# A change to a kernel

A Trainium2 kernel in raw Bass. Each change is traced through the code before it is run; then its result is given, and at the end why.

## The inputs

From the reference program:

~~~python
D_MODEL = 1024
BATCH = 1
SEQ = 256
DEPTH = 2
HEAD_DIM = 64
RWKV_DIM = 3 * D_MODEL // 8
CONV_DIM = D_MODEL // 4
ATTN_DIM = D_MODEL - RWKV_DIM - CONV_DIM
RWKV_HEADS = RWKV_DIM // HEAD_DIM
CONV_GROUPS = CONV_DIM // HEAD_DIM
ATTN_HEADS = ATTN_DIM // HEAD_DIM
DECAY_LORA = 32
ICLR_LORA = 32
VRES_LORA = 16
GATE_LORA = 64
RWKV_IN = 3 * RWKV_DIM + DECAY_LORA + ICLR_LORA + GATE_LORA
CONV_IN = 3 * CONV_DIM
ATTN_IN = 3 * ATTN_DIM
N_IN = RWKV_IN + CONV_IN + ATTN_IN
CONV_WIDTH = 3
DILATED_PATTERNS = ((128, 1), (512, 4), (2048, 16))
ATTN_BLOCK = 128
DIL_SPAN = ATTN_BLOCK * 16
ROPE_THETA = 10000.0
D_FF = 3584
N_EXPERTS = 8
TOP_K = 2
MOE_BLOCK = 128
N_DENSE = (DEPTH + 1) // 2
N_MOE = DEPTH // 2
NORM_EPS = 1e-6
GN_EPS = 64e-5
kernel_name = 'hybrid_rwkv7_shortconv_dilatedattn_moe'
~~~

The reference program's inputs, by name, type and shape:

~~~text
x: float32 [1, 256, 1024]
mix_norm: float32 [2, 1024]
w_in: float32 [2, 1024, 3200]
tshift_mu: float32 [2, 1280]
vres_w_in: float32 [1, 1024, 16]
vres_mu: float32 [1, 16]
vres_v0: float32 [1, 384]
vres_v2: float32 [1, 16, 384]
decay_w0: float32 [2, 384]
decay_w2: float32 [2, 32, 384]
iclr_a0: float32 [2, 384]
iclr_a2: float32 [2, 32, 384]
gate_g2: float32 [2, 64, 384]
k_k: float32 [2, 384]
k_a: float32 [2, 384]
r_k: float32 [2, 6, 64]
ln_x_w: float32 [2, 384]
ln_x_b: float32 [2, 384]
conv_w: float32 [2, 3, 256]
conv_out_norm: float32 [2, 4, 64]
q_norm: float32 [2, 64]
k_norm: float32 [2, 64]
attn_out_norm: float32 [2, 6, 64]
w_o: float32 [2, 1024, 1024]
ffn_norm: float32 [2, 1024]
dense_wg: float32 [1, 1024, 3584]
dense_wu: float32 [1, 1024, 3584]
dense_wd: float32 [1, 3584, 1024]
router: float32 [1, 1024, 8]
moe_wg: float32 [1, 8, 1024, 3584]
moe_wu: float32 [1, 8, 1024, 3584]
moe_wd: float32 [1, 8, 3584, 1024]
~~~

## The kernel

This version passes the check below. Parts that the changes do not touch are left out, as marked.

~~~python
from contextlib import ExitStack
import numpy as np
import concourse.bass as bass
from concourse import mybir
F32 = mybir.dt.float32
F32R = mybir.dt.float32r
I32 = mybir.dt.int32
U32 = mybir.dt.uint32
U8 = mybir.dt.uint8
ALU = mybir.AluOpType
ACT = mybir.ActivationFunctionType
AX = mybir.AxisListType
P = 128
# ... lines 14 to 17 left out
RW = 384
NRT = RW // P
HEADS = 6
HD = 64
# ... lines 22 to 25 left out
C = 64
NC = T // C
# ... lines 28 to 58 left out
        at, n = CONST_COLS[name]
# ... lines 60 to 98 left out
    for lev in range(6):
# ... lines 100 to 104 left out
def decoder_trunk(nc, x, consts, masks, params, lora, vres_v2, w_in, w_o, dense_wg, dense_wu, dense_wd,
                  router, gains, moe_wg, moe_wu, moe_wd, h_rows, out):
    with ExitStack() as ctx:
        def sem(name):
            return ctx.enter_context(nc.semaphore(name))
        ring = ctx.enter_context(nc.sbuf_tensor("ring", [P, SLOTS, HALF], F32))
        ARENA = 26220
        arena = ctx.enter_context(nc.sbuf_tensor("arena", [P, ARENA], F32))
        mask8 = ctx.enter_context(nc.sbuf_tensor("mask8", [P, 12 * C], U8))
# ... lines 114 to 127 left out
        psum = ctx.enter_context(nc.psum_tensor("bank", [P, 8, 512], F32))
        bank = [psum[:, b, :] for b in range(8)]
# ... lines 130 to 135 left out
            def take(self, n):
                a = self.at
                self.at += n
                assert self.at <= self.size, (self.at, self.size)
                return self.ap[:, a:a + n]
        keep = Region(arena[:, :], ARENA)
# ... lines 142 to 147 left out
        hT = keep.take(KT * T).rearrange("p (k t) -> p k t", k=KT)
        small = keep.take(320)
        rms, eps, gn_eps = small[:, 300:302], small[:, 302:303], small[:, 303:304]
        conv_rms = small[:, 304:312]
        x_sums, root_of = small[:, 312:314], small[:, 314:315]
        top_gap = small[:, 160:162]
        phase = keep.at
        pT = keep.take(22 * T).rearrange("p (k t) -> p k t", k=22)
        v_att = keep.take(2 * RW).rearrange("p (b n) -> p b n", b=2)
        v_first = keep.take(NRT * T).rearrange("p (i t) -> p i t", i=NRT)
# ... lines 158 to 164 stand in the diff
        tok_all = keep.take(4 * RW)
        lora_in = keep.take(T)
        pv = keep.take(T)
        state = arena[:, keep.at - 2 * T:keep.at - 2 * T + NRT * HD].rearrange("p (i v) -> p i v", i=NRT)
        head_rn = keep.take(T)
        sq_qk = keep.take(6 * T).rearrange("p (k t) -> p k t", k=6)
        o_tok = sq_qk.rearrange("p k t -> p (k t)")[:, 0:2 * RW].rearrange("p (b h d) -> p b h d", b=2, h=HEADS)
        o_sq = sq_qk.rearrange("p k t -> p (k t)")[:, 2 * RW:4 * RW].rearrange("p (b h d) -> p b h d", b=2, h=HEADS)
        probs = [keep.take(3 * P) for _ in range(2)]
# ... lines 174 to 180 stand in the diff
        lt = over.take(ALL)
        lv = over.take(ALL)
        p1 = over.take(ALL)
        extra = Region(spare[:, :], EXTRA)
        tok_a = extra.take(2 * RW)
        tok_v = extra.take(2 * RW)
        ta_t = extra.take(NRT * T).rearrange("p (i t) -> p i t", i=NRT)
# ... lines 188 to 191 left out
        tok_k = hT.rearrange("p k t -> p (k t)")[:, 0:2 * RW]
# ... lines 193 to 218 left out
        def const(name, rows=P):
            at, n = CONST_COLS[name]
            return cst[0:rows, at:at + n]
# ... lines 222 to 224 left out
        def spread(ap, n):
            return ap.rearrange("p (a m) -> p a m", a=1).to_broadcast([ap.shape[0], n, ap.shape[1]])
# ... lines 227 to 236 left out
        def token_block(ap, h, c):
            q = c % 2 * C
            at = c // 2 * RW + h * HD
            return ap[q:q + C, at:at + HD]
        def feature_block(ap, h, c):
            e = h % 2 * HD
# ... lines 243 to 248 stand in the diff
        ones = const("ones")
        selin = const("selin").rearrange("p (t m) -> p t m", t=6)
        selout = const("selout", SEL_GROUPS[0] * SEL_STEP).rearrange("p (t m) -> p t m", t=6)
        lmask = mask8[:, :].rearrange("p (a l m) -> p a l m", a=2, l=6)
        eye = const("eye")
# ... lines 254 to 286 left out
        unit_kept = sem("unit_kept")
# ... lines 288 to 306 left out
        rope_ready = sem("rope_ready")
        inv_init = sem("inv_init")
        bonus_biased = sem("bonus_biased")
# ... lines 310 to 318 stand in the diff
        tt_done = sem("tt_done")
        inv_ready = sem("inv_ready")
        invt_ready = sem("invt_ready")
# ... lines 322 to 327 left out
        u_done = sem("u_done")
        u_ready = sem("u_ready")
        yc_done = sem("yc_done")
# ... lines 331 to 403 left out
        N_UNITS = (26, 27)
        UNIT0 = (0, 26)
        LORAS = (3, 4)
        LORA0 = (0, 3)
        def units(l):
            got = []
            for place, ch in enumerate(CHUNKS):
                mine = [("cm", n) for n in range(4 * ch, 4 * ch + 4) if n < 22]
# ... lines 412 to 415 left out
                got += [(place, *m, i == 0, i == len(mine) - 1) for i, m in enumerate(mine)]
            return got
# ... lines 418 to 424 stand in the diff
               for l in range(L) for i, ch in enumerate(SPLIT_IN)}
        WO0 = [l * 4 * (len(SPLIT_IN) + 2 + 3 * NJ) + 4 * len(SPLIT_IN) for l in range(L)]
# ... lines 427 to 431 left out
        def bank_place(l, u):
            place = units(l)[u][0]
            i = u - min(v for v, w in enumerate(units(l)) if w[0] == place)
# ... lines 435 to 441 left out
        def kept(l, kind, n):
            return UNIT0[l] + [u[1:3] for u in units(l)].index((kind, n)) + 1
# ... lines 444 to 462 left out
        slot_of, count_of, before = [], [], []
# ... lines 464 to 479 left out
        PIECES_E = 2 * PER_E
        e_count = [16 * (filled[e_slot[i]] + i // SLOTS + 1) for i in range(PER_E)]
        e_before = [user[e_slot[i]] for i in range(SLOTS)]
        place_of = {key: i for i, key in enumerate(ORDER)}
# ... lines 484 to 487 left out
        SUM_BANKS = (7, 5, 3, 5)
        WO_BANKS = (0, 1, 6, 7)
        TURN_AT = 2
        ROWS_BANKS = ((2, 3), (4, 0))
        TURN_BANKS = (2, 3, 4, 5)
        WARM = 5
        N_INPUTS = 4
        block = ctx.enter_context(nc.Block())
        @block.sync
        def _(sp):
# ... lines 498 to 500 left out
            def fetch(kind, slot, w, j, hf):
# ... lines 502 to 504 left out
                lo, hi = CW * j, min(CW * (j + 1), w.shape[1])
# ... lines 506 to 530 left out
            def moe_pass(p):
# ... lines 532 to 543 left out
                with sp.Fori(0, NE - 1) as e:
                    done = e * PIECES_E + 2 * base
                    for i in range(AHEAD, PER_E + AHEAD):
                        sp.wait_ge(lo_ready, done + 2 * (i - SLOTS + 1))
# ... lines 548 to 557 left out
        def _(pool):
# ... lines 559 to 563 left out
            def convolution(l):
                pool.wait_ge(unit_kept, UNIT0[l] + N_UNITS[l])
# ... lines 566 to 578 left out
            pool.wait_ge(params_in, 16)
            pool.wait_ge(consts_in, 16)
            for l in range(L):
# ... lines 582 to 589 stand in the diff
                pool.wait_ge(tt_done, 10 * l + 10)
                pool.memset(y_cross[0:C, 0:RW], 0.0).then_inc(yc_zero, 1)
            def moe_pass(p):
# ... lines 593 to 632 left out
        def _(pe):
            def mm(out_, lhsT, rhs, start=True, stop=True):
                return pe.matmul(out_, lhsT, rhs, start=start, stop=stop)
# ... lines 636 to 702 left out
            def project(l, place, kind, n, first, final, u):
# ... lines 704 to 710 left out
                b, _, seen = bank_place(l, u)
                if seen:
                    pe.wait_ge(unit_kept, UNIT0[l] + seen)
# ... lines 714 to 733 left out
            def project_together(l, ch, mine, us0, hooks):
                for q in range(PIECES):
                    pe.wait_ge(lo_ready, IN0[l, ch] + q + 1)
                    if q == 0:
                        seen = max(bank_place(l, us0 + i)[2] for i in range(len(mine)))
                        if seen:
                            pe.wait_ge(unit_kept, UNIT0[l] + seen)
                    for i in range(2):
                        k = 2 * q + i
                        if ch == CHUNKS[0] and k == 0:
                            pe.wait_ge(h_high, KT * 2 * l + 1)
                            for low in range(2):
                                if low:
                                    pe.wait_ge(h_low, KT * 2 * l + 1)
                                for m, (kind, n) in enumerate(mine):
                                    b, at, _ = bank_place(l, us0 + m)
# ... lines 750 to 755 left out
                        for m, (kind, n) in enumerate(mine):
                            b, at, _ = bank_place(l, us0 + m)
# ... lines 758 to 790 left out
                                 skip_group_check=True)
                return last
            def token_major(src, u, b):
                for i in range(NRT):
# ... lines 795 to 811 stand in the diff
                    return [(2 * i + e, c) for c2 in range(2) for i in range(NRT) for c in (2 * c2, 2 * c2 + 1)]
                def times_gram(h, c):
                    return mm(place(0, h, c, c % 2), crossed_block(gram[0], h, c), crossed_block(inv, h, c))
                def step(h, c):
                    return mm(place(6, h, c, (c + h) % 2), block_of(invT, h, c), block_of(lt, h, c))
                def step_turned(h, c):
                    return mm(place(4, h, c, c % 2), block_of(lt, h, c), block_of(invT, h, c))
                def token_products(u, b, lhs, rhs):
                    for h in range(HEADS):
                        for c in (2 * u, 2 * u + 1):
                            q = c % 2 * C
                            last = mm(bank[b][q:q + C, h * HD:(h + 1) * HD], block_of(lhs, h, c),
# ... lines 824 to 871 stand in the diff
                            last = step_turned(h, c)
                            last2 = step(h2, c2)
                        last.then_inc(tt_done, 1)
                        last2.then_inc(ti_done, 1)
                    else:
                        for h, c in blocks(0):
                            last = step_turned(h, c)
                        last.then_inc(tt_done, 1)
                        pe.wait_ge(lt_kept, 10 * l + 2 * lev)
                        pe.wait_ge(invt_ready, 12 * l + 2 * lev)
                    for h, c in blocks(1):
# ... lines 883 to 893 stand in the diff
                    pe.wait_ge(tok_kept, 8 * l + 5 + u)
                    token_major(bT, u, 6 + u)
                times_v(l, 4)
                pe.wait_ge(invt_ready, 12 * l + 12)
                for u in range(2):
                    pe.wait_ge(lv_kept, 2 * l + u + 1)
                    token_products(u, 4 + u, invT, lv).then_inc(p1_done, 1)
                pe.wait_ge(lv_kept, 2 * l + 2)
                for u in range(2):
                    for h in range(HEADS):
# ... lines 904 to 915 left out
                def outputs(chunks, lhs, rhs, first):
                    for h in range(HEADS):
# ... lines 918 to 920 left out
                                             token_block(rhs, h, c), start=first and h == 0, stop=not first,
                                             skip_group_check=True)
# ... lines 923 to 929 stand in the diff
                                      feature_block(src, h, c), state[e:e + HD, i, :])
                        last.then_inc(done, 1)
                pe.wait_ge(p1_kept, 2 * l + 1)
                pe.wait_ge(tok_kept, 8 * l + 8)
# ... lines 934 to 939 stand in the diff
                from_state(1)
                state_terms(1, tok_k, tok_v, True, False)
# ... lines 942 to 948 stand in the diff
                from_state(2)
                state_terms(2, tok_k, tok_v, True, False)
# ... lines 951 to 956 left out
                outputs((2, 3), gram[3], tok_v, True)
                spread_conv(l)
                pe.wait_ge(u_ready, 3 * l + 3)
                outputs((2, 3), gram[2], u_tok, False).then_inc(y_done, 1)
# ... lines 961 to 975 left out
            def spread_conv(l):
                pe.wait_ge(conv_ready, l + 1)
                pe.wait_ge(o_ready, HEADS * l + HEADS)
# ... lines 979 to 985 left out
            def scores(l, h):
                qT, kT = pT[:, 16:19, :], pT[:, 19:22, :]
                a = HEADS * l + h
                r = slice(h % 2 * HD, h % 2 * HD + HD)
                if h == 0:
                    pe.wait_ge(rope_ready, l + 1)
                else:
                    pe.wait_ge(sc_read, a)
                mm(bank[2][:, 0:P], qT[r, h // 2, 0:P], kT[r, h // 2, 0:P])
                last = mm(bank[2][:, P:3 * P], qT[r, h // 2, P:T], kT[r, h // 2, :])
                if h == HEADS - 1:
                    pe.wait_ge(conv_squared, l + 1)
                    for b in range(2):
                        for t in range(2):
                            at = 3 * P + b * 4 + t * 2
                            last = mm(bank[2][:, at:at + 2], conv_sq[t][:, b * P:(b + 1) * P],
                                      const("selin").rearrange("p (t r) -> p t r", t=6)[:, 0, 0:2])
                last.then_inc(sc_done, 1)
# ... lines 1004 to 1011 left out
            def times_v(l, h):
# ... lines 1013 to 1017 left out
                mm(bank[3][:, 448:512], probs_t[:, 2 * P:3 * P], v_att[:, 1, cols], False, True).then_inc(pv_done, 1)
# ... lines 1019 to 1033 left out
            def turn_output(l):
                pe.wait_ge(on_ready, l + 1)
                pe.wait_ge(o_ready, HEADS * l + HEADS)
# ... lines 1037 to 1042 left out
            for l in range(L):
# ... lines 1044 to 1066 left out
                for u, unit in enumerate(us):
# ... lines 1068 to 1078 left out
                    if at == ("cm", 7):
# ... lines 1080 to 1082 left out
                    if at == ("cm", 13):
                        head_spread(2 * l + 1, 3, (5, 6))
                    if at == ("cm", 14):
                        pe.wait_ge(bonus_in, l + 1)
# ... lines 1087 to 1092 stand in the diff
                    for m in (2 * j, 2 * j + 1):
                        out_tile(l, 6, (m,))
                        last = out_tile(l, 7, (m,), True)
# ... lines 1096 to 1186 left out
            mm(bank[6][:, 16:24], ones, sel[:, 8:16], False, True).then_inc(rank_done, 1)
# ... lines 1188 to 1297 left out
        def _(act):
# ... lines 1299 to 1303 left out
            def copy(o, i, **kw):
                return act.activation(o, i, ACT.Copy, **kw)
            def high_h(n, ks=range(KT)):
                for k in ks:
                    act.wait_ge(h_ready, KT * n + k + 1)
                    copy(h_hi[:, k, :], hT[:, k, :]).then_inc(h_high, 1)
            def split_in(l, ch, pieces=range(4)):
                for q in pieces:
# ... lines 1312 to 1315 left out
                    copy(w_hi[:, q, :], ring[:, slot_of[n], q % 2 * PIECE:(q % 2 + 1) * PIECE]).then_inc(hi_ready, 1)
            def split_out(l, i):
                k = WO_ORDER[i]
                n = halves[("o", l, k // 2, 0)]
                act.wait_ge(ring_in[slot_of[n]], count_of[n])
                act.wait_ge(pc_free, WO0[l] + i + 1)
                copy(w_hi[:, i % 4, :], ring[:, slot_of[n], k % 2 * PIECE:(k % 2 + 1) * PIECE]).then_inc(hi_ready, 1)
            def keep_rows(hf):
# ... lines 1324 to 1327 left out
                for b in range(2):
                    copy(x_tok[:, b, 512 * hf:512 * (hf + 1)], bank[ROWS_BANKS[hf][b]][:, :]).then_inc(act_turned, 1)
            def norm(n, ready, between=None):
                done, base, tiles = ready
# ... lines 1332 to 1335 left out
                for i in range(KT // tiles):
                    act.wait_ge(done, base + i + 1)
# ... lines 1338 to 1342 left out
                act.activation(rms, bank[SUM_BANKS[n]][:, 0:2], ACT.Sqrt, bias=eps, scale=1.0 / D).then_inc(rt_ready, 1)
                between(range(2, 3))
            def first_norm():
# ... lines 1346 to 1353 left out
                act.activation(rms, x_sums, ACT.Sqrt, bias=eps, scale=1.0 / D).then_inc(rt_ready, 1)
# ... lines 1355 to 1369 left out
            def keep_unit(l, kind, n):
# ... lines 1371 to 1377 left out
                else:
                    if l:
                        copy(pv_tok[:, n, :], b[:, P:P + VRES]).then_inc(pv_kept, 1)
                    ins = copy(v_att[:, n, 2 * P:3 * P], b[:, 0:P])
                ins.then_inc(unit_kept, 1)
            def keep_pair(l, ch, kind, n):
# ... lines 1384 to 1386 left out
                copy(pT[:, n:n + 2, :] if kind == "cm" else v_att[:, 0:2, 0:2 * P], b).then_inc(unit_kept, 2)
            def keep_lora(l, n, o, banks, func, bias):
                act.wait_ge(lora_done, min(LORA0[l] + n // 2 * 2 + 2, LORA0[l] + LORAS[l]))
                for i in range(NRT):
                    src = bank[banks[i // 2]][:, i % 2 * T:i % 2 * T + T]
                    if bias:
                        last = act.activation(o[:, i, :], src, func, bias=param(l, bias, i))
                    else:
                        last = copy(o[:, i, :], src)
                last.then_inc(lora_kept, 1)
            def recurrence(l):
# ... lines 1398 to 1423 stand in the diff
                    if lev >= 3:
                        output_squares(l, lev - 3)
                keep_probs(l, 4)
                for u in range(2):
                    act.wait_ge(lv_done, 2 * l + u + 1)
                    copy(lv[:, u * RW:(u + 1) * RW], bank[u][:, 0:RW]).then_inc(lv_kept, 1)
                for u in range(2):
                    keep_tok(6 + u, tok_b[:, u * RW:(u + 1) * RW], 6 + u)
                act.wait_ge(p1_done, 2 * l + 1)
                copy(u_tok[0:C, 0:RW], bank[4][0:C, 0:RW])
                copy(p1[C:P, 0:RW], bank[4][C:P, 0:RW]).then_inc(p1_kept, 1)
                act.wait_ge(p1_done, 2 * l + 2)
                copy(p1[:, RW:2 * RW], bank[5][:, 0:RW]).then_inc(p1_kept, 1)
                exponentials(l, 5)
                def keep_cross(c):
                    act.wait_ge(yc_done, 3 * l + c)
                    q, u = c % 2 * C, c // 2
                    copy(y_cross[q:q + C, u * RW:(u + 1) * RW].rearrange("p (i e d) -> p e i d", i=NRT, e=2),
                         psum[q:q + C, 0:2, 0:NRT * HD].rearrange("p e (i d) -> p e i d", i=NRT)).then_inc(
# ... lines 1443 to 1451 left out
                act.wait_ge(o_squared, HEADS * (l + 1))
                act.activation(small[:, 96:108], small[:, 96:108], ACT.Sqrt, bias=eps, scale=1.0 / HD).then_inc(on_root, 1)
# ... lines 1454 to 1458 left out
                for i in range(2):
                    act.wait_ge(conv_out, 2 * l + i + 1)
                    copy(h_hi[:, 3 + i, :], pT[:, 10 + i, :]).then_inc(conv_high, 1)
# ... lines 1462 to 1469 left out
                for i in range(NRT):
                    act.wait_ge(y_out, NRT * l + i + 1)
                    copy(h_hi[:, i, :], pT[:, i, :]).then_inc(y_high, 1)
                split_out(l, 7)
            def output_squares(l, h):
                act.wait_ge(o_ready, HEADS * l + h + 1)
# ... lines 1476 to 1488 left out
            def keep_probs(l, h):
                act.wait_ge(tp_done, HEADS * l + h + 1)
                copy(probs_t, bank[3][:, 0:3 * P]).then_inc(tp_kept, 1)
            def dense_split(kind, j, pieces=range(4)):
                for q in pieces:
# ... lines 1494 to 1497 left out
                    copy(w_hi[:, q, :], ring[:, slot_of[n], q % 2 * PIECE:(q % 2 + 1) * PIECE]).then_inc(
                        hi_ready, 1)
            def split(kind, j, at1, pieces=range(4)):
                for q in pieces:
# ... lines 1502 to 1507 left out
                    copy(w_hi[:, q, :], raw).then_inc(hi_ready, 1)
            for l in range(L):
# ... lines 1510 to 1523 left out
                act.wait_ge(unit_kept, kept(l, "cm", 21))
                act.wait_ge(mask_set, 1)
                act.activation(sq_qk, pT[:, 16:22, :], ACT.Square).then_inc(qk_sq, 1)
# ... lines 1527 to 1550 left out
                for kind, n in [("cm", n) for n in (4, 5, 6, 7, 12, 13, 14, 15)]:
                    keep_unit(l, kind, n)
                    if (kind, n) == ("cm", 5):
                        act.wait_ge(cs_ready, l + 1)
                        then(act.activation(inv_w.rearrange("p i (c t) -> p i c t", c=NC), w65[:, :, :, 1:C + 1],
                                            ACT.Exp, scale=DECAY))
# ... lines 1557 to 1562 stand in the diff
                if l:
                    act.dma_start(gain_rows, gains).then_inc(gain_in, 16)
                    split("g", 0, 0, range(0, 2))
# ... lines 1566 to 1569 left out
                    act.activation(rms, rms, ACT.Sqrt, bias=eps, scale=1.0 / D).then_inc(rt_ready, 1)
# ... lines 1571 to 1576 left out
                if l == 0:
# ... lines 1578 to 1584 left out
                    def dense_high(j):
# ... lines 1586 to 1589 left out
                        copy(da_parts(j)[0], dense_act).then_inc(da_high, 1)
# ... lines 1591 to 1601 left out
            act.activation(top_gap, top_gap, ACT.Exp).then_inc(route_exp, 1)
# ... lines 1603 to 1607 left out
            def moe_pass(p):
                def gathered(at1):
                    for f in range(2):
                        act.wait_ge(ga_done, at1 * 2 + (f + 1))
                        copy(xg_hi[:, f * CW:(f + 1) * CW], bank[1 + 2 * f][:, :]).then_inc(ga_kept, 1)
# ... lines 1613 to 1617 left out
                def turned(j, at1):
                    act.wait_ge(at_done, at1 * NJ + (j + 1))
                    copy(at_hi[:, j % 2, :], bank[6][:, :]).then_inc(at_kept, 1)
# ... lines 1621 to 1664 left out
        def _(dve):
# ... lines 1666 to 1679 left out
            def split_out(l, i):
                k = WO_ORDER[i]
                n = halves[("o", l, k // 2, 0)]
                dve.wait_ge(hi_ready, WO0[l] + i + 1)
                TT(w_lo[:, i % 4, :], ring[:, slot_of[n], k % 2 * PIECE:(k % 2 + 1) * PIECE],
                   w_hi[:, i % 4, :].bitcast(F32), ALU.subtract).then_inc(lo_ready, 1)
# ... lines 1686 to 1736 left out
                rows = slice(0, SEL_STEP * SEL_GROUPS[n % 2])
                then(TS(head_rn[rows, :], bank[b][rows, 0:T], first, second, *ops))
                dve.reciprocal(head_rn[rows, :], head_rn[rows, :]).then_inc(hs_rec, 1)
# ... lines 1740 to 1762 stand in the diff
                        keep_output(l, lev - 2)
                    for e in range(2):
                        if lev < 5:
                            dve.wait_ge(ti_done, 8 * l + 2 * (lev - 1) + e + 1)
                            dve.wait_ge(inv_ready, 10 * l + 2 * (lev - 1) + e + 1)
                            copied(half(inv, e), lmask[:, 0, lev, :], 6 + e).then_inc(inv_ready, 1)
# ... lines 1769 to 1774 stand in the diff
                for q in range(2):
                    TS(ta_t.rearrange("p i (u q t) -> p u i q t", u=2, q=2)[:, :, :, q, :],
                       bank[q][:, 0:QUAD].rearrange("p (u i t) -> p u i t", u=2, i=NRT), 1.0, None,
                       ALU.mult).then_inc(ta_kept, 1)
                def state_update(c):
                    ci = 3 * l + c
                    dve.wait_ge(st_done, ci + 1)
                    end = w65[:, :, c, C:C + 1].to_broadcast([P, NRT, HD])
# ... lines 1783 to 1788 left out
                def add_u(c):
# ... lines 1790 to 1792 left out
                    dve.wait_ge(u_done, 3 * l + c)
# ... lines 1794 to 1851 left out
                for i in range(NRT):
                    dve.wait_ge(yb_ready, NRT * l + i + 1)
                    TT(pT[:, i, :], pT[:, i, :], g_gate[:, i, :], ALU.mult).then_inc(y_out, 1)
                dve.wait_ge(y_out, NRT * (l + 1))
                for i in range(NRT):
                    dve.wait_ge(y_high, NRT * l + i + 1)
                    TT(h_lo[:, i, :], pT[:, i, :], h_hi[:, i, :].bitcast(F32), ALU.subtract).then_inc(y_low, 1)
                split_out(l, 6)
                split_out(l, 7)
            def largest_score(l, h):
# ... lines 1862 to 1869 left out
                STT(pr, bank[2][:, 0:3 * P], HD ** -0.5, const("bias"), ALU.mult, ALU.add).then_inc(sc_read, 1)
# ... lines 1871 to 1901 left out
            dve.memset(eps, NORM_EPS).then_inc(eps_set, 1)
            dve.wait_ge(params_in, 16)
            for l in range(L):
# ... lines 1905 to 1908 left out
                rT, kT, vT = pT[:, 0:3, :], pT[:, 3:6, :], pT[:, 6:9, :]
# ... lines 1910 to 1927 left out
                dve.wait_ge(unit_kept, kept(l, "cm", 9))
                shift(l, pT[:, 9:10, :], lambda i: param(l, "mu", 9), tmp1, lora_in).then_inc(lora_ready, 1)
                dve.wait_ge(lora_ready, l + 1)
                if l:
                    dve.wait_ge(unit_kept, kept(l, "vres", 0))
# ... lines 1933 to 1944 left out
                dve.wait_ge(unit_kept, kept(l, "cm", 2))
# ... lines 1946 to 1953 left out
                dve.wait_ge(unit_kept, kept(l, "cm", 5))
# ... lines 1955 to 1958 left out
                TT(tmp1, kk, kk, ALU.mult).then_inc(hs_sq, 1)
# ... lines 1960 to 1963 left out
                for i in range(NRT):
                    last = STT(kT[:, i, :], tmp2[:, i, :], 1.0, kT[:, i, :], ALU.add, ALU.mult)
                then(last)
                for i in range(NRT):
                    last = STT(tmp2[:, i, :], rT[:, i, :], param(l, "r_k", i), kT[:, i, :], ALU.mult, ALU.mult)
                last.then_inc(bonus_in, 1)
# ... lines 1970 to 1976 stand in the diff
                then(shift(l, vT, lambda i: param(l, "mu", 6 + i), tmp1))
                if l == 0:
                    then(TS(v_first, vT, 1.0, None, ALU.mult))
                else:
                    dve.wait_ge(lora_kept, LORA0[l] + 4)
                    then(TT(tmp1, v_first, vT, ALU.subtract))
                    then(TT(tmp1, tmp1, bonus, ALU.mult))
                    then(TT(vT, vT, tmp1, ALU.add))
# ... lines 1985 to 1994 left out
                TT(bonus[:, 2, :], bank[7][:, 0:T], vT[:, 2, :], ALU.mult).then_inc(bonus_ready, 1)
# ... lines 1996 to 1999 left out
                TT(bT, a_gate, inv_w, ALU.mult).then_inc(rw_ready, 1)
# ... lines 2001 to 2108 left out
            def moe_pass(p):
                def place_tokens():
                    hot16 = onehot.rearrange("p b e s -> p (b e) s")
                    TT(hot16, spread(const("iota"), 2 * NE), stretch(rank, P), ALU.is_equal).then_inc(oh_ready, 1)
# ... lines 2113 to 2223 left out
~~~

## The check

Each version is built for the chip and then run in the instruction-level simulator with its race detector on. The run must end, and the outputs must be finite and agree with the reference within bounds. A version can fail by a data race, a semaphore race, a deadlock, NaN or inf, wrong values, a read of memory that it has not written, or a refusal by the build. The simulator fills memory that was never written with NaN and refuses most reads of bytes that still belong to an earlier tile.

## Change 1, to the kernel above

~~~diff
--- before.py
+++ after.py
@@ -158,7 +158,9 @@
         w65 = keep.take(NRT * NC * (C + 1)).rearrange("p (i c t) -> p i c t", i=NRT, c=NC)
         QUAD = 2 * NRT * C
         ALL = 2 * QUAD
-        gram = [keep.take(ALL) for _ in range(4)]
+        grams = keep.take(4 * ALL)
+        gram = [grams[:, n * ALL:(n + 1) * ALL] for n in (0, 2, 1, 3)]
+        k_grams = grams[:, 2 * ALL:4 * ALL].rearrange("p (s e u x) -> p e u s x", s=2, e=2, u=2)
         inv_w, a_gate, tmp1, tmp2 = [g.rearrange("p (i t) -> p i t", i=NRT) for g in gram]
         g_gate = keep.take(NRT * T).rearrange("p (i t) -> p i t", i=NRT)
         bonus = keep.take(NRT * T).rearrange("p (i t) -> p i t", i=NRT)
@@ -174,7 +176,8 @@
         assert keep.at <= ARENA
         kk = tok_all[:, 0:2 * RW].rearrange("p (i t) -> p i t", i=NRT)
         sig_w = tok_all[:, 2 * RW:4 * RW].rearrange("p (i t) -> p i t", i=NRT)
-        aT, bT = kk, sig_w
+        aT, r_scaled, bT = kk, sig_w, pT[:, 0:NRT, :]
+        a_and_r = tok_all.rearrange("p (s i t) -> p s i t", s=2, i=NRT)
         over = Region(ring[:, FIRST_OVER:SLOTS, :].rearrange("p s n -> p (s n)"), (SLOTS - FIRST_OVER) * HALF)
         inv = over.take(ALL)
         invT = over.take(ALL)
@@ -243,6 +246,13 @@
             return ap[e:e + HD, h // 2, c * C:(c + 1) * C]
         def by_six(ap):
             return ap.rearrange("p (a t) -> p a t", t=C)
+        def wide_blocks(ap):
+            return ap.rearrange("p (u i t) -> p u i t", u=2, i=NRT)
+        def two_banks(b, s):
+            at = s * NRT * C
+            return psum[:, b:b + 2, at:at + NRT * C]
+        def spread_wide(ap):
+            return ap.rearrange("p (a b m) -> p a b m", a=1, b=1).to_broadcast([ap.shape[0], 2, NRT, ap.shape[1]])
         def half(ap, e):
             return ap[:, e * QUAD:(e + 1) * QUAD]
         ident = const("ident")
@@ -310,9 +320,9 @@
         tok_done = sem("tok_done")
         tok_kept = sem("tok_kept")
         gram_done = sem("gram_done")
-        raw_kept = sem("raw_kept")
+        k_kept = sem("k_kept")
+        b_kept = sem("b_kept")
         raw_masked = sem("raw_masked")
-        g4_kept = sem("g4_kept")
         lt_done = sem("lt_done")
         lt_kept = sem("lt_kept")
         ti_done = sem("ti_done")
@@ -418,7 +428,7 @@
         SPLIT_IN = (4, 5, 2, 0, 1)
         TOGETHER = (4, 5, 2, 0)
         UNIT_BANKS = {4: (0, 0, 1, 1), 5: (2, 2, 3, 3), 6: (0, 1, 0), 2: (2, 2, 3, 3), 0: (0, 0, 1, 1), 1: (2, 3, 0, 1),
-                      3: (2, 3, 0, 1)}
+                      3: (2, 3, 1, 0)}
         SINGLE = (10, 11)
         SINGLE0 = (0, 10)
         IN0 = {(l, ch): l * 4 * (len(SPLIT_IN) + 2 + 3 * NJ) + 4 * i
@@ -582,8 +592,11 @@
                 pool.wait_ge(unit_done, SINGLE0[l] + SINGLE[l])
                 pool.tensor_copy(by_six(inv), spread(eye, 2 * HEADS)).then_inc(inv_init, 1)
                 pool.tensor_copy(by_six(invT), spread(eye, 2 * HEADS)).then_inc(inv_init, 1)
-                for n, mask in ((1, "strict"), (2, "incl")):
-                    pool.wait_ge(raw_kept, 2 * l + n)
+                pool.wait_ge(b_kept, 2 * l + 2)
+                pool.tensor_tensor(by_six(gram[2]), by_six(gram[2]), spread(const("incl"), 2 * HEADS),
+                                   ALU.mult).then_inc(raw_masked, 1)
+                pool.wait_ge(k_kept, 2 * l + 2)
+                for n, mask in ((1, "strict"), (3, "incl")):
                     pool.tensor_tensor(by_six(gram[n]), by_six(gram[n]), spread(const(mask), 2 * HEADS),
                                        ALU.mult).then_inc(raw_masked, 1)
                 convolution(l)
@@ -795,17 +808,16 @@
                     last = pe.transpose(bank[b][:, i * P:(i + 1) * P], src[:, i, u * P:(u + 1) * P], ident)
                 last.then_inc(tok_done, 1)
             def recurrence(l):
-                kT, vT, rT = pT[:, 3:6, :], pT[:, 6:9, :], pT[:, 0:3, :]
-                def gram_product(x1, x2, b0, crossed=False, heads=(0, 1)):
-                    for u in range(2):
-                        for i in range(NRT):
-                            for c in (2 * u, 2 * u + 1):
-                                for e in heads:
-                                    h = 2 * i + e
-                                    q = (c + h) % 2 * C if crossed else c % 2 * C
-                                    last = mm(bank[b0 + e][q:q + C, (u * NRT + i) * C:(u * NRT + i + 1) * C],
-                                              feature_block(x1, h, c), feature_block(x2, h, c))
-                    return last
+                kT, vT = pT[:, 3:6, :], pT[:, 6:9, :]
+                def pairs_of(heads):
+                    return [(2 * i + e, 2 * u + q) for u in range(2) for i in range(NRT) for q in range(2) for e in heads]
+                def narrow(x1, x2, b, h, c):
+                    q, at = (c + h) % 2 * C, (c // 2 * NRT + h // 2) * C
+                    return mm(bank[b][q:q + C, at:at + C], feature_block(x1, h, c), feature_block(x2, h, c))
+                def with_a_and_r(x, b, h, c):
+                    q, e = c % 2 * C, h % 2 * HD
+                    o = bank[b + c // 2][q:q + C, 0:2 * NRT * C].rearrange("p (s i t) -> p s i t", s=2, i=NRT)
+                    return mm(o[:, :, h // 2, :], feature_block(x, h, c), a_and_r[e:e + HD, :, h // 2, c * C:(c + 1) * C])
                 def place(b, h, c, q):
                     return bank[b + h % 2][q * C:(q + 1) * C, (c // 2 * NRT + h // 2) * C:(c // 2 * NRT + h // 2 + 1) * C]
                 def blocks(e):
@@ -824,48 +836,61 @@
                                       token_block(rhs, h, c))
                     return last
                 pe.wait_ge(hs_used, 2 * l + 2)
-                token_major(vT, 0, 5)
-                token_major(vT, 1, 6)
-                pe.wait_ge(unit_kept, UNIT0[l] + N_UNITS[l])
-                scores(l, 0)
-                for u in range(2):
-                    pe.wait_ge(tok_kept, 8 * l + u + 1)
-                    token_major(kT, u, 5 + u)
                 pe.wait_ge(rw_ready, l + 1)
                 pe.wait_ge(bonus_ready, l + 1)
-                pe.wait_ge(tok_kept, 8 * l + 4)
-                gram_product(bT, aT, 4, True).then_inc(gram_done, 1)
-                gram_product(aT, bT, 6, True).then_inc(gram_done, 1)
-                gram_product(bT, aT, 0, False, (1,)).then_inc(gram_done, 1)
+                pe.wait_ge(unit_kept, kept(l, "cm", 14))
+                for (h, c), (h2, c2) in zip(pairs_of((0,)), pairs_of((1,))):
+                    with_a_and_r(bT, 4, h, c)
+                    last = narrow(bT, aT, 1, h2, c2)
+                last.then_inc(gram_done, 1)
+                for h, c in pairs_of((0, 1)):
+                    last = narrow(aT, bT, 6 + h % 2, h, c)
+                last.then_inc(gram_done, 1)
                 pe.wait_ge(sc_read, HEADS * l + 1)
-                gram_product(kT, aT, 2).then_inc(gram_done, 1)
+                for h, c in pairs_of((0,)):
+                    last = with_a_and_r(kT, 2, h, c)
+                last.then_inc(gram_done, 1)
+                pe.wait_ge(unit_kept, UNIT0[l] + N_UNITS[l])
                 for lev in range(1, 6):
-                    pe.wait_ge(inv_ready, 10 * l + 2 * lev)
                     if lev == 1:
-                        pe.wait_ge(invt_ready, 12 * l + 2)
-                    for (h, c), (h2, c2) in zip(blocks(0), blocks(1)):
-                        last = times_gram(h, c)
-                        last2 = times_gram(h2, c2)
-                    last.then_inc(lt_done, 1)
-                    last2.then_inc(lt_done, 1)
-                    if lev == 1:
-                        gram_product(kT, rT, 6).then_inc(gram_done, 1)
-                        pe.wait_ge(raw_kept, 2 * l + 1)
-                        gram_product(bT, rT, 2).then_inc(gram_done, 1)
+                        pe.wait_ge(inv_ready, 10 * l + 1)
+                        for h, c in blocks(0):
+                            last = times_gram(h, c)
+                        last.then_inc(lt_done, 1)
+                        pe.wait_ge(k_kept, 2 * l + 1)
+                        for h, c in pairs_of((1,)):
+                            last = with_a_and_r(bT, 2, h, c)
+                        last.then_inc(gram_done, 1)
+                        pe.wait_ge(inv_ready, 10 * l + 2)
+                        for h, c in blocks(1):
+                            last = times_gram(h, c)
+                        last.then_inc(lt_done, 1)
+                    else:
+                        pe.wait_ge(inv_ready, 10 * l + 2 * lev)
+                        pe.wait_ge(tok_kept, 8 * l + lev - 1)
+                        for (h, c), (h2, c2) in zip(blocks(0), blocks(1)):
+                            last = times_gram(h, c)
+                            last2 = times_gram(h2, c2)
+                        last.then_inc(lt_done, 1)
+                        last2.then_inc(lt_done, 1)
                     if lev >= 2:
                         times_v(l, lev - 2)
                     if lev == 5:
                         scores(l, 5)
                         token_major(aT, 0, 6)
                         token_major(aT, 1, 7)
-                    if lev == 1:
-                        pe.wait_ge(g4_kept, l + 1)
                     pe.wait_ge(lt_kept, 10 * l + 2 * (lev - 1) + 1)
                     pe.wait_ge(invt_ready, 12 * l + 2 * (lev - 1) + 1)
                     if lev < 5:
                         for h, c in blocks(0):
                             last = step(h, c)
                         last.then_inc(ti_done, 1)
+                        if lev == 1:
+                            pe.wait_ge(invt_ready, 12 * l + 2)
+                            for h, c in pairs_of((1,)):
+                                last = with_a_and_r(kT, 2, h, c)
+                            last.then_inc(gram_done, 1)
+                            pe.wait_ge(b_kept, 2 * l + 2)
                         pe.wait_ge(lt_kept, 10 * l + 2 * lev)
                         pe.wait_ge(invt_ready, 12 * l + 2 * lev)
                         for (h, c), (h2, c2) in zip(blocks(0), blocks(1)):
@@ -883,11 +908,13 @@
                         last = step_turned(h, c)
                     last.then_inc(tt_done, 1)
                     if lev == 1:
-                        pe.wait_ge(raw_kept, 2 * l + 2)
+                        pe.wait_ge(k_kept, 2 * l + 2)
+                    if lev < 5:
+                        token_major((vT, kT)[lev // 3], (lev - 1) % 2, 0)
                     turn_probs(l, lev - 1)
                     if lev < 5:
                         scores(l, lev)
-                pe.wait_ge(raw_masked, 2 * l + 1)
+                pe.wait_ge(raw_masked, 3 * l + 2)
                 for u in range(2):
                     token_products(u, u, gram[1], tok_v).then_inc(lv_done, 1)
                 for u in range(2):
@@ -923,7 +950,7 @@
                     return last
                 def from_state(c):
                     q = c % 2 * C
-                    for src, b, done in ((ta_t, 6, u_done), (rT, 0, yc_done)):
+                    for src, b, done in ((ta_t, 6, u_done), (r_scaled, 0, yc_done)):
                         for h in range(HEADS):
                             i, e = h // 2, h % 2 * HD
                             last = mm(bank[b + h % 2][q:q + C, i * HD:(i + 1) * HD],
@@ -934,6 +961,7 @@
                 state_terms(0, tok_k, tok_v, True, False)
                 state_terms(0, tok_b, u_tok, False, True).then_inc(st_done, 1)
                 pe.wait_ge(p1_kept, 2 * l + 2)
+                pe.wait_ge(raw_masked, 3 * l + 3)
                 outputs((0, 1), gram[3], tok_v, True)
                 pe.wait_ge(ta_kept, 2 * l + 2)
                 pe.wait_ge(st_ready, 3 * l + 1)
@@ -942,7 +970,6 @@
                 turn_probs(l, 5)
                 pe.wait_ge(u_ready, 3 * l + 1)
                 state_terms(1, tok_b, u_tok, False, True).then_inc(st_done, 1)
-                pe.wait_ge(raw_masked, 2 * l + 2)
                 outputs((0, 1), gram[2], u_tok, False)
                 pe.wait_ge(st_ready, 3 * l + 2)
                 pe.wait_ge(yc_kept, 3 * l + 1)
@@ -1087,6 +1114,8 @@
                         for i in range(NRT):
                             last = mm(bank[(4, 7)[i // 2]][:, i % 2 * T:i % 2 * T + T], const("pair"), tmp2[:, i, :])
                         last.then_inc(bonus_sum, 1)
+                        pe.wait_ge(unit_kept, kept(l, "cm", 12))
+                        scores(l, 0)
                 recurrence(l)
                 out_tile(l, 5, range(KT)).then_inc(pc_free, 1)
                 for j in range(4):
@@ -1398,26 +1427,35 @@
                 def keep_tok(n, o, b):
                     act.wait_ge(tok_done, 8 * l + n + 1)
                     copy(o, bank[b][:, 0:RW]).then_inc(tok_kept, 1)
-                def keep_raw(n, b0):
-                    act.wait_ge(gram_done, 6 * l + (4, 6)[n])
-                    for e in range(2):
-                        last = copy(half(gram[1 + n], e), bank[b0 + e][:, 0:QUAD])
-                    last.then_inc(raw_kept, 1)
-                for n, tok in enumerate((tok_v, tok_k)):
-                    for u in range(2):
-                        keep_tok(2 * n + u, tok[:, u * RW:(u + 1) * RW], 5 + u)
+                def keep_b(e, b):
+                    if e:
+                        act.wait_ge(gram_done, 5 * l + 4)
+                    else:
+                        act.wait_ge(invt_ready, 12 * l + 1)
+                    copy(half(gram[2], e).rearrange("p (u x) -> p u x", u=2), two_banks(b, 1)).then_inc(b_kept, 1)
+                def keep_k(n, e):
+                    act.wait_ge(gram_done, 5 * l + n)
+                    copy(k_grams[:, e], psum[:, 2:4, 0:2 * NRT * C].rearrange("p u (s x) -> p u s x", s=2)).then_inc(
+                        k_kept, 1)
+                def keep_lt(lev, e):
+                    act.wait_ge(lt_done, 10 * l + 2 * (lev - 1) + e + 1)
+                    copy(half(lt, e), bank[e][:, 0:QUAD]).then_inc(lt_kept, 1)
                 exponentials(l, 0)
-                keep_raw(0, 2)
+                keep_k(3, 0)
                 for lev in range(1, 6):
                     if lev >= 2:
                         keep_probs(l, lev - 2)
-                    for e in range(2):
-                        act.wait_ge(lt_done, 10 * l + 2 * (lev - 1) + e + 1)
-                        copy(half(lt, e), bank[e][:, 0:QUAD]).then_inc(lt_kept, 1)
+                    keep_lt(lev, 0)
                     if lev == 1:
-                        keep_raw(1, 2)
+                        keep_b(1, 2)
+                        keep_b(0, 4)
+                    keep_lt(lev, 1)
+                    if lev == 1:
+                        keep_k(5, 1)
                     else:
                         exponentials(l, lev - 1)
+                    if lev < 5:
+                        keep_tok(lev - 1, (tok_v, tok_k)[lev // 3][:, (lev - 1) % 2 * RW:((lev - 1) % 2 + 1) * RW], 0)
                     if lev == 5:
                         for u in range(2):
                             keep_tok(4 + u, tok_a[:, u * RW:(u + 1) * RW], 6 + u)
@@ -1557,6 +1595,7 @@
                         act.activation(w65, w65, ACT.Exp, scale=-DECAY).then_inc(w_ready, 1)
                     if (kind, n) == ("cm", 12):
                         root(2 * l + 1)
+                        act.activation(root_of, eps, ACT.Exp)
                     if n in (7, 12, 13, 14):
                         split_out(l, (7, 12, 13, 14).index(n))
                 recurrence(l)
@@ -1740,23 +1779,21 @@
             def recurrence(l):
                 def copied(ap, mask, b):
                     return dve.copy_predicated(by_six(ap), spread(mask, 6), by_six(bank[b][:, 0:QUAD]))
-                def masked(n, e, mask, b):
-                    return TT(by_six(half(gram[n], e)), by_six(bank[b][:, 0:QUAD]), spread(const(mask), 6), ALU.mult)
+                def copied_wide(ap, mask, b):
+                    return dve.copy_predicated(wide_blocks(ap), spread_wide(mask),
+                                               two_banks(b, 0).rearrange("p u (i t) -> p u i t", i=NRT))
                 largest_score(l, 0)
-                split_out(l, 2)
+                dve.wait_ge(gram_done, 5 * l + 1)
+                TT(wide_blocks(half(gram[0], 0)), two_banks(4, 0).rearrange("p u (i t) -> p u i t", i=NRT),
+                   spread_wide(const("strict")), ALU.mult)
                 dve.wait_ge(inv_init, 2 * l + 2)
-                dve.wait_ge(gram_done, 6 * l + 2)
-                for e in range(2):
-                    masked(0, e, "strict", 4 + e)
-                    copied(half(inv, e), lmask[:, 0, 0, :], 6 + e).then_inc(inv_ready, 1)
-                dve.wait_ge(gram_done, 6 * l + 3)
-                for e in range(2):
-                    copied(half(invT, e), lmask[:, 1, 0, :], (4, 1)[e]).then_inc(invt_ready, 1)
-                dve.wait_ge(gram_done, 6 * l + 5)
-                for e in range(2):
-                    last = masked(3, e, "incl", 6 + e)
-                last.then_inc(g4_kept, 1)
-                split_out(l, 3)
+                dve.wait_ge(gram_done, 5 * l + 2)
+                copied(half(inv, 0), lmask[:, 0, 0, :], 6).then_inc(inv_ready, 1)
+                copied_wide(half(invT, 0), lmask[:, 1, 0, :], 4).then_inc(invt_ready, 1)
+                TT(by_six(half(gram[0], 1)), by_six(bank[1][:, 0:QUAD]), spread(const("strict"), 6), ALU.mult)
+                copied(half(inv, 1), lmask[:, 0, 0, :], 7).then_inc(inv_ready, 1)
+                dve.wait_ge(b_kept, 2 * l + 1)
+                copied_wide(half(invT, 1), lmask[:, 1, 0, :], 2).then_inc(invt_ready, 1)
                 for lev in range(1, 6):
                     if lev >= 2:
                         largest_score(l, lev - 1)
@@ -1769,6 +1806,8 @@
                         dve.wait_ge(tt_done, 10 * l + 2 * (lev - 1) + e + 1)
                         dve.wait_ge(invt_ready, 12 * l + 2 * (lev - 1) + e + 1)
                         copied(half(invT, e), lmask[:, 1, lev, :], 4 + e).then_inc(invt_ready, 1)
+                    if lev <= 2:
+                        split_out(l, lev + 1)
                 largest_score(l, 5)
                 keep_output(l, 4)
                 dve.wait_ge(ta_done, l + 1)
@@ -1970,7 +2009,7 @@
                 dve.wait_ge(bonus_in, l + 1)
                 dve.wait_ge(w_ready, l + 1)
                 TT(kT, kT, inv_w, ALU.mult)
-                TT(rT.rearrange("p i (c t) -> p i c t", c=NC), rT.rearrange("p i (c t) -> p i c t", c=NC),
+                TT(r_scaled.rearrange("p i (c t) -> p i c t", c=NC), rT.rearrange("p i (c t) -> p i c t", c=NC),
                    w65[:, :, :, 1:C + 1], ALU.mult)
                 head_factor(2 * l + 1, 4, 1e-24, None, (ALU.max,))
                 dve.wait_ge(unit_kept, kept(l, "cm", 7))
~~~

### Trace

1. Hunks in order.
- Lines 158: one `grams` block; `gram[1]` and `gram[2]` swap places; `k_grams` view over slots 2 and 3.
- Lines 174: `bT` moves from `sig_w` to `pT[:, 0:NRT, :]`; `r_scaled` takes `sig_w`; `a_and_r` views both halves of `tok_all`.
- Lines 243: helpers `wide_blocks`, `two_banks`, `spread_wide`.
- Lines 310: `raw_kept`, `g4_kept` go; `k_kept`, `b_kept` come.
- Lines 418: chunk 3 banks become (2, 3, 1, 0).
- Lines 582: Pool masks `gram[2]`, `gram[1]`, `gram[3]`; `raw_masked` is 3 per layer.
- Lines 795 to 942: PE Gram products, token turns (bank 0), waits, `r_scaled` in `from_state`.
- Lines 1087: `scores(l, 0)` moves to the unit ("cm", 14) hook.
- Lines 1398: ACT keeps, reordered.
- Lines 1557: an extra Exp into `root_of`.
- Lines 1740, 1769: DVE masking and copies; `split_out` 2 and 3 move into the levels.
- Lines 1970: scaled r goes to `r_scaled`.

2. Layout. NRT·C = 192, QUAD = 384, ALL = 768 = NRT·T. The tuple (0, 2, 1, 3) puts gram[1] in slot 2 and gram[3] in slot 3. `k_grams` splits 1536 columns as s, e, u, x = 2·2·2·192, so s=0 is gram[1], s=1 is gram[3]. `k_grams[:, e]` is [P, 2, 2, 192], and the source `psum[:, 2:4, 0:384]` as p u s x matches. The arena total is unchanged.

3. Products. `with_a_and_r` writes `bank[b + c // 2]` as s, i, t: s=0 from aT, s=1 from r_scaled, since `a_and_r` has kk first. Output and moving operands are both [64, 2, 64], inside one bank, 128 columns. Is the crossed layout of gram[0] kept? For even h, (c+h)%2 = c%2, so the uncrossed product serves; for odd h, `narrow(bT, aT, 1, ...)` uses (c+h)%2. invT needs the uncrossed one: e=0 from banks 4, 5 and e=1 from banks 2, 3, both s=0. The values agree with the removed calls.

4. Do different row tiles meet in one bank? The Trainium skill's PSUM page says different row tiles must not access the same bank together. First zip: heads e=0 (rows 0-63) go to banks 4, 5; e=1 (rows 64-127) to bank 1. Second: e=0 in bank 6, e=1 in bank 7. Then kT e=0 in banks 2, 3; bT e=1 enters 2, 3 only after `k_kept >= 2l+1`, which ACT raises after gram_done 5l+3. kT e=1 uses the same rows as bT e=1. No clash.

5. gram_done per layer: 1 (banks 4, 5, 1), 2 (6, 7), 3 (kT e0), 4 (bT e1), 5 (kT e1). `keep_k(3, 0)`, `keep_b(1, 2)` on 5l+4 and `keep_k(5, 1)` match these. `keep_b(0, 4)` waits invt_ready 12l+1, raised after DVE has read banks 4, 5, so ACT and DVE do not collide there. For banks 2, 3 DVE waits `b_kept >= 2l+1`, so ACT finishes first.

6. Level 1 for l = 0, checked for a cycle. DVE: gram[0] half 0 after gram_done 1; inv half 0 (inv_ready 1); invT half 0 (invt_ready 1); gram[0] half 1, inv half 1 (inv_ready 2); then b_kept 1. PE: inv_ready 1, times e0 (lt_done 1), k_kept 1, bT e1 (gram_done 4), inv_ready 2, times e1. ACT: keep_k on 3, keep_lt(1,0), keep_b(1,2) on 4 (b_kept 1), keep_b(0,4) (b_kept 2), keep_lt(1,1), keep_k(5,1). PE after lt_kept 1: step e0 to bank 6, invt_ready 2, kT e1, gram_done 5, b_kept 2, lt_kept 2. Each wait is met by an earlier action on another engine, so no cycle is present.

7. Overwrites in that level. Bank 1 is reused by times e1 after inv_ready 2, behind DVE's bank 1 read on a strict-FIFO queue. Bank 6 is rewritten after inv_ready 1. kT e1 overwrites banks 2, 3 after invt_ready 2, which implies b_kept 1. Banks 4, 5 are rewritten by `step_turned` after b_kept 2. Scores and `turn_probs` reuse banks 2, 3 after `k_kept >= 2l+2`.

8. Token turns. Levels 1 to 4 give vT u0, vT u1, kT u0, kT u1: lev//3 is 0, 0, 1, 1, and ACT uses the same formula. Bank 0 is free, since lt_kept was awaited. Level lev ≥ 2 waits `tok_kept >= 8l+lev-1`: level 2 needs 8l+1, level 5 needs 8l+4. That is before `times_gram` overwrites bank 0. Counts 5 to 8 still belong to aT and bT. tok_v is first read after level 5, hence written.

9. Masks. Pool raises raw_masked 3l+1 for gram[2], 3l+2 for gram[1], 3l+3 for gram[3]. PE waits 3l+2 before gram[1] and 3l+3 before gram[3]; the removed later wait for gram[2] is covered. Pool gets b_kept and k_kept 2l+2 in level 1, so `convolution(l)` still precedes the conv_squared needed by scores(l, 5).

10. Storage of bT and r_scaled. DVE writes r_scaled from rT after w_ready. `bT` then overwrites rT; r's other printed read, the bonus product, precedes bonus_in. y is written into pT after the recurrence. Does anything overwrite r_scaled before `from_state(3)`? Previously that half held bT only until `token_major(bT, 1)`, so a later tenant is conceivable. tok_b cannot be there: ACT's first keep could overlap the second turn of bT. y_cross cannot either: Pool clears it after tt_done 10l+10, before bT is turned. The definition of u_tok is left out, so that point stays open; no printed line writes there.

11. gram reuse of a_gate, tmp1, tmp2: ACT's copies follow gram_done, whose products waited on rw_ready and bonus_ready. That orders the printed DVE and PE reads first.

12. Early scores. Units 12 to 15 take banks 2, 3, 1, 0; the hook waits `kept(l, "cm", 12)` before writing bank 2, and units 14 and 15 use banks 1 and 0. `narrow` into bank 1 follows kept 14, and bank 0 is used after all units are kept. PE blocks on rope_ready here; its producer is left out, but it depends on columns 16 to 21, which ACT awaits before this group. bonus_sum is already raised, so DVE can proceed. kT to bank 2 waits sc_read.

13. Operand legality. `copied_wide` has PSUM data, an SBUF mask and three free dims; existing code uses p u i t forms of that rank. DVE and ACT write SBUF. Only one DVE tensor input is in PSUM. The extra Exp reads eps, already read by earlier ACT square roots; any reader of `root_of` is left out.

14. `split_out(l, 2)` and `(l, 3)` run after levels 1 and 2, with hi_ready raised in the unit loop. Order 2, 3 is kept before 6, 7, and out_tile comes after the recurrence.

15. Weighing: no printed line gives a fault. The riskiest new access is bT e=1 and kT e=1 sharing banks 2, 3 with two readers, closed by `pe.wait_ge(invt_ready, 12 * l + 2)` together with `dve.wait_ge(b_kept, 2 * l + 1)`. Remaining doubt lies in hidden tenants of `tok_all`. The forecast is a pass.

Verdict before the run: it passes the check (chance of passing: 77 in 100).

### Result

The version passed the check. It also gave the right result on a Trainium2 chip.

## Why change 1 passed

A near version failed with a data race:

~~~text
PsumBankConflict: PSUM bank conflict (core 0): Activation READ(bank) and the earlier DVE READ(bank) both use PSUM bank 4, partitions 0-31, and nothing orders them: the earlier instruction is DVE instruction #122 and engine Activation is only synchronized with DVE instructions through #117.
Prior Instruction I-12542 : DVE TensorTensor wait:S[gram_done]>=1 out=[dt.float32@arena_set+16526:[[26220, 128], [1, 384]]] in=[dt.float32@bank_set+2048:[[4096, 128], [512, 2], [1, 192]], dt.float32@arena_set+1024:[[26220, 128], [0, 2], [0, 3], [1, 64]]] op=AluOpType.mult 
[cut]
~~~

From that version to this one (the hunks that bear on the fault; 6 others are left out):

~~~diff
--- before.py
+++ after.py
@@ -1436,10 +1428,9 @@
                     act.wait_ge(tok_done, 8 * l + n + 1)
                     copy(o, bank[b][:, 0:RW]).then_inc(tok_kept, 1)
-                def keep_tails(n, o, u):
-                    act.wait_ge(tok_done, 8 * l + n + 1)
-                    b = TOKEN_TAILS[u]
-                    copy(o.rearrange("p (i t) -> p i t", i=NRT), psum[:, b:b + NRT, 3 * P:4 * P]).then_inc(tok_kept, 1)
-                def keep_b(n, e, b):
-                    act.wait_ge(gram_done, 5 * l + n)
+                def keep_b(e, b):
+                    if e:
+                        act.wait_ge(gram_done, 5 * l + 4)
+                    else:
+                        act.wait_ge(invt_ready, 12 * l + 1)
                     copy(half(gram[2], e).rearrange("p (u x) -> p u x", u=2), two_banks(b, 1)).then_inc(b_kept, 1)
                 def keep_k(n, e):
@@ -1450,5 +1441,4 @@
                     act.wait_ge(lt_done, 10 * l + 2 * (lev - 1) + e + 1)
                     copy(half(lt, e), bank[e][:, 0:QUAD]).then_inc(lt_kept, 1)
-                keep_b(1, 0, 4)
                 exponentials(l, 0)
                 keep_k(3, 0)
@@ -1458,13 +1448,13 @@
                     keep_lt(lev, 0)
                     if lev == 1:
-                        keep_b(4, 1, 2)
+                        keep_b(1, 2)
+                        keep_b(0, 4)
                     keep_lt(lev, 1)
                     if lev == 1:
                         keep_k(5, 1)
-                        for n, tok in enumerate((tok_v, tok_k)):
-                            for u in range(2):
-                                keep_tails(2 * n + u, tok[:, u * RW:(u + 1) * RW], u)
                     else:
                         exponentials(l, lev - 1)
+                    if lev < 5:
+                        keep_tok(lev - 1, (tok_v, tok_k)[lev // 3][:, (lev - 1) % 2 * RW:((lev - 1) % 2 + 1) * RW], 0)
                     if lev == 5:
                         for u in range(2):
@@ -1803,5 +1793,5 @@
                 TT(by_six(half(gram[0], 1)), by_six(bank[1][:, 0:QUAD]), spread(const("strict"), 6), ALU.mult)
                 copied(half(inv, 1), lmask[:, 0, 0, :], 7).then_inc(inv_ready, 1)
-                dve.wait_ge(gram_done, 5 * l + 4)
+                dve.wait_ge(b_kept, 2 * l + 1)
                 copied_wide(half(invT, 1), lmask[:, 1, 0, :], 2).then_inc(invt_ready, 1)
                 for lev in range(1, 6):
~~~

The easiest place to break is a bank of Gram products that two engines read. `with_a_and_r(bT, 4, h, c)` puts the aT product and the r product side by side in banks 4 and 5; DVE reads the first through `two_banks(4, 0)`, ACT the second through `two_banks(b, 1)`. The columns differ, the bank does not.

The rule is in the message and in the Trainium skill's PSUM page: two engines may not access one bank and quadrant together, read against read included.

In the near version `keep_b(1, 0, 4)` waited only on `gram_done` 5l+1, the value on which DVE's mask multiply also starts. The message gives that multiply as #122, `bank_set+2048`, which is 4·512, bank 4. It does not print the ACT instruction; `keep_b(1, 0, 4)` is the likely one.

Here `act.wait_ge(invt_ready, 12 * l + 1)` holds ACT until `copied_wide(half(invT, 0), ..., 4)`, DVE's last read of banks 4 and 5 before PE rewrites them, is done. Banks 2 and 3 take the opposite order: ACT reads first, and `dve.wait_ge(b_kept, 2 * l + 1)` holds DVE. The near version released both readers there on `gram_done` 5l+4, the same fault by reading (not run).

The trace in hindsight. The forecast was right. Step 5 decided it: it closed both shared pairs, banks 4 and 5 by invt_ready 12l+1 and banks 2 and 3 by `b_kept >= 2l+1`, the very lines that the near version lacks. Step 6 showed that these two opposite waits form no cycle.

Recounted: slots (0, 2, 1, 3), three `raw_masked` and five `gram_done` per layer, and tok_kept 8l+1 to 8l+4 for levels 2 to 5.

Step 15 called banks 2 and 3 the riskiest; the recorded conflict is on bank 4, which step 5 covers.

Steps 10, 12 and 13 rested partly on left-out lines: u_tok's place, the producer of rope_ready, readers of `root_of`. The passing run settles these for the checker, and the chip result was also right.

To carry over. When one matmul packs two products into a PSUM bank and different engines evacuate them, check that a semaphore raised after the first engine's last read of that bank holds the second; disjoint columns and a shared producer wait do not order them.
